# A change to a kernel

A Trainium2 kernel in raw Bass. Each change is traced through the code before it is run; then its result is given, and at the end why.

## The inputs

From the reference program:

~~~python
D_MODEL = 1024
BATCH = 1
SEQ = 256
DEPTH = 1
PLE_DIM = 256
MIX_WIDTH = D_MODEL
HG_WIDTH = D_MODEL // 2
HG_HEADS = 4
HG_DK = HG_WIDTH // HG_HEADS
HG_DV = HG_WIDTH // HG_HEADS
HG_CHUNK = 64
SB_WIDTH = MIX_WIDTH - HG_WIDTH
SB_HEADS = 8
SB_DH = SB_WIDTH // SB_HEADS
SB_BLOCK = 128
D_FF = -(-8 * D_MODEL // (3 * 256)) * 256
IN_COLS = 4 * HG_WIDTH + 3 * SB_WIDTH
EPS = 1e-6
D_MIX = D_MODEL
D_LRU = D_MIX // 2
LRU_HEADS = 8
LRU_HEAD_DIM = D_LRU // LRU_HEADS
CONV_WIDTH = 4
LRU_C = 8.0
D_GLA = D_MIX - D_LRU
GLA_HEADS = 4
GLA_DV = D_GLA // GLA_HEADS
GLA_DK = GLA_DV // 2
GLA_GATE_RANK = 16
GLA_GATE_NORM = 16.0
GLA_CHUNK = 64
N_GROUPS = 4
EXPERTS_PER_GROUP = 8
N_EXPERTS = N_GROUPS * EXPERTS_PER_GROUP
TOP_K = 2
D_EXPERT = D_MODEL // 2
MOE_BLOCK = 256
D_IN_PROJ = 2 * D_LRU + 2 * GLA_HEADS * GLA_DK + 2 * D_GLA + GLA_GATE_RANK
_drawn_inputs = setup_inputs
def setup_inputs(seed=0):
    out = dict(first_inputs(seed))
    for name, value in second_inputs(seed + 1).items():
        if name != "x":
            out[name + "_2"] = value
    return out
def setup_inputs(seed=0):
    import zlib
    import numpy as np
    out = dict(_drawn_inputs(seed))
    spreads = {}
    factors = {'conv_b_2': 3.393,
     'lru_br_2': 23.312,
     'lru_bi_2': 7.56,
     'gla_ba_2': 8.0,
     'b_coarse_2': 28.581,
     'b_fine_2': 8.0}
    for name, (base, spread) in spreads.items():
        noise = np.random.default_rng([zlib.crc32(name.encode()), seed]).standard_normal(out[name].shape)
        drawn = base * np.exp(spread * noise) if base else spread * noise
        out[name] = __import__('jax').numpy.asarray(drawn.astype(out[name].dtype))
    for name, factor in factors.items():
        out[name] = (out[name] * factor).astype(out[name].dtype)
    return out
~~~

## The kernel

This version passes the check below. Parts that the changes do not touch are left out, as marked.

~~~python
from contextlib import ExitStack
import concourse.bass as bass
from concourse import mybir
F32 = mybir.dt.float32
F32R = mybir.dt.float32r
I32 = mybir.dt.int32
U32 = mybir.dt.uint32
ALU = mybir.AluOpType
ACT = mybir.ActivationFunctionType
AX = mybir.AxisListType
P = 128
EPS = 1e-6
# ... lines 13 to 15 left out
def build_program(nc, d, out):
    T, D = d["x"].shape[1:]
    KT = D // P
    TT = T // P
    D_FF = d["w_down"].shape[1]
    IN1 = d["w_in"].shape[2]
# ... lines 22 to 24 left out
    HT = HW // P
# ... lines 26 to 28 left out
    SCALE_SB = float(SB_DH) ** -0.5
# ... lines 30 to 43 left out
    CH = 2048
    assert (T, D, DE, NE) == (256, 1024, 512, 32) and HW == 512
    ctx = ExitStack()
    with ctx:
# ... lines 48 to 59 stand in the diff
                       (("wout1", D // 512), ("pgate", D // 512), ("wout2", D // 512))):
            group, rounds = layers[0][0], 0
            for layer, n in layers:
                for j in range(2):
                    shared[f"{layer}_full{j}"] = (f"{group}_slot{j}_full", 16 * rounds)
                    shared[f"{layer}_hi{j}"] = (f"{group}_slot{j}_hi", 2 * rounds)
                    shared[f"{layer}_lo{j}"] = (f"{group}_slot{j}_lo", 2 * rounds)
# ... lines 67 to 73 stand in the diff
                "dve": ["hid_ready", "yt_out0", "yt_out1", "byt_out0", "byt_out1"],
                "pe": ["down_done", "gu_free0", "gu_free1", "d_free0", "d_free1"]}
        for names in FREE.values():
            for name in names:
# ... lines 78 to 84 stand in the diff
                ("act_b", (("lam", 3), ("glr_out", 1), ("gv_out", 2), ("ga", 5), ("ge_ready", 4),
                           ("lgate_out", 8), ("lru_a", 1), ("lru_th", 1), ("gelu_tanh", 1),
# ... lines 87 to 93 stand in the diff
                ("dve_b", (("gs_ready", 2), ("lam_v", 3), ("conv", 16), ("ls_ready", 1),
                           ("b64_ready", 8), ("b256_ready", 2), ("la_ready", 4), ("gi_ready", 1),
                           ("gelu_a", 2), ("gelu_in", 1), ("a2_ready", 1), ("lru_m", 1),
                           ("gelu_y", 1), ("u_ready", 1), ("lru_h", 4), ("og_rinv", 2),
                           ("og_normed", 2), ("x2_ready", 8), ("cs_ready", 1), ("a_set", 1),
                           ("dm_ready", 1), ("h2lo", 4), ("tbl_ready", 2), ("psel_ready", 2), ("pw_ready", 2),
# ... lines 100 to 106 stand in the diff
                          ("gl_done", 6), ("og_done", 2), ("og_ss", 2), ("lgt_done", 1), ("lg_done", 1),
                          ("tok_done", 4), ("rank_done", 1), ("xtok_done", 4), ("xs_done", 8), ("pwt_done", 2),
                          ("pw_done", 1), ("yt_done", 8), ("comb_done", 4)))):
            done = 0
            for name, n in steps:
                shared[name] = (f"{engine}_steps", done)
                done += n
        sems = {}
        def sem(name):
            name, _ = shared.get(name, (name, 0))
            if name not in sems:
                sems[name] = ctx.enter_context(nc.semaphore(name))
            return sems[name]
# ... lines 120 to 125 left out
        slot = [Wlo[:, i * CH:(i + 1) * CH] for i in range(6)]
# ... lines 127 to 129 left out
        projR = sb("projR", [P, (IN1 // P) * T])
        R24, R24_r = with_float32r("R24", [P, 3 * KT * T])
        hT = sb("hT", [P, KT * T])
        mixin = sb("mixin", [P, KT * T])
# ... lines 134 to 140 left out
        uT = R24[:, 0:KT * T]
# ... lines 142 to 147 left out
        ident = sb("ident", [P, P])
        ones = sb("ones", [P, T])
# ... lines 150 to 156 left out
        epsc = sb("epsc", [P, 1])
        vrow = sb("vrow", [P, P])
        brow = sb("brow", [P, P])
# ... lines 160 to 163 left out
        VROWS = [("attn_pre_norm", KT), ("hg_lower_gamma", 2 * HT), ("hg_out_norm", HT),
# ... lines 165 to 172 left out
        NV = at
        def v(name, k=0):
            return vec[:, VO[name] + k:VO[name] + k + 1]
        bank = [ctx.enter_context(nc.psum_tensor(f"bank{i}", [P, 512], F32)) for i in range(8)]
        def tile(region, k, n=1):
            return region[:, k * T:(k + n) * T]
# ... lines 179 to 188 left out
        crep = sb("crep", [P, KT * 36])
        csil = sb("csil", [P, KT])
        cnow = crep[:, KT * 32:KT * 36]
        def upto(name, value=1):
            _, before = shared.get(name, (name, 0))
            return sem(name), value + before
        def signal_free(e, engine):
# ... lines 196 to 202 stand in the diff
        wout2 = ("wout2", d["w_out_2"][0], D // 256, (2, 3), (6, 7, 8, 9), (2, 3), SRC_LO)
        IN2_FULL = IN2 // 256 * 256
        HALF = CH // 2
        def sp_load(sp, layer, i, j):
            name, w, _, sl = layer[:4]
            sp.dma_start(slot[sl[j]].rearrange("p (k n) -> p k n", k=KT),
                         w.rearrange("(k p) n -> p k n", p=P)[:, :, bass.ds(i * 512 + j * 256, 256)]
                         ).then_inc(sem(f"{name}_full{j}"), 16)
        def sp_dense(sp, layer):
            name, n = layer[0], layer[2]
            for j in range(2):
                sp_load(sp, layer, 0, j)
# ... lines 215 to 218 left out
        def act_hi(act, layer, i, j):
            name, sl, parts = layer[0], layer[3], layer[4]
            act.wait_ge(*upto(f"{name}_full{j}", i * 16 + 16))
            for h in range(2):
                c = slice(h * HALF, (h + 1) * HALF)
                act.activation(slot_r[parts[2 * j]][:, c], slot[sl[j]][:, c], ACT.Copy
                               ).then_inc(sem(f"{name}_hi{j}"), 1)
        def dve_lo(dve, layer, i, j):
            name, sl, parts = layer[0], layer[3], layer[4]
            for h in range(2):
                c = slice(h * HALF, (h + 1) * HALF)
                dve.wait_ge(*upto(f"{name}_hi{j}", i * 2 + (h + 1)))
                dve.tensor_tensor(slot_r[parts[2 * j + 1]][:, c], slot[sl[j]][:, c],
                                  slot_r[parts[2 * j]][:, c].bitcast(F32), ALU.subtract
                                  ).then_inc(sem(f"{name}_lo{j}"), 1)
        def act_first(act, layer):
            for j in range(2):
                act_hi(act, layer, 0, j)
        def dve_first(dve, layer):
            for j in range(2):
                dve_lo(dve, layer, 0, j)
        def act_dense(act, layer, dst, func=ACT.Copy):
            name, n, bk = layer[0], layer[2], layer[5]
            def copy_out(i, j):
                act.activation(dst[:, bass.ds(i * 1024 + j * 512, 512)], bank[bk[j]][:, :], func
                               ).then_inc(sem(f"{name}_out{j}"), 1)
            with act.Fori(1, n // 2) as i:
                for j in range(2):
                    act.wait_ge(*upto(f"{name}_done{j}", i))
                    act_hi(act, layer, i, j)
                    copy_out(i - 1, j)
            for j in range(2):
                act.wait_ge(*upto(f"{name}_done{j}", n // 2))
                copy_out(n // 2 - 1, j)
        def dve_dense(dve, layer):
            with dve.Fori(1, layer[2] // 2) as i:
                for j in range(2):
                    dve_lo(dve, layer, i, j)
        def act_source(act, name, src, at, ready):
            for b in range(4):
                ready(b)
                act.activation(tile(R24_r[:, at[0]:at[0] + KT * T], 2 * b, 2), tile(src, 2 * b, 2),
                               ACT.Copy).then_inc(sem(f"{name}_src_hi"), 1)
        def dve_source(dve, name, src, at):
            for b in range(4):
                dve.wait_ge(*upto(f"{name}_src_hi", b + 1))
                dve.tensor_tensor(tile(R24_r[:, at[1]:at[1] + KT * T], 2 * b, 2),
                                  tile(src, 2 * b, 2),
                                  tile(R24_r[:, at[0]:at[0] + KT * T], 2 * b, 2).bitcast(F32),
                                  ALU.subtract).then_inc(sem(f"{name}_src_lo"), 1)
        def pe_chunk(pe, b, parts, at, name):
            w_hi, w_lo = slot_r[parts[0]], slot_r[parts[1]]
            x_hi, x_lo = (R24_r[:, a:a + KT * T] for a in at)
            for t in range(2):
                for k in range(KT):
                    c = slice(k * 256 + t * P, k * 256 + (t + 1) * P)
                    o = b[:, t * T:(t + 1) * T]
                    pe.matmul(o, w_hi[:, c], tile(x_hi, k), start=(k == 0), stop=False)
                    pe.matmul(o, w_hi[:, c], tile(x_lo, k), start=False, stop=False)
                    mm = pe.matmul(o, w_lo[:, c], tile(x_hi, k), start=False, stop=(k == KT - 1))
            mm.then_inc(sem(name), 1)
# ... lines 280 to 287 left out
        def rms_of(name):
            return rms[:, T:2 * T] if name == "nsb" else rms[:, 0:T]
        def act_norm(act, name, src, n, width, ready, layer=None):
            for b in range(n // 2):
                ready(b)
                act.activation(tile(sq, 2 * b, 2), tile(src, 2 * b, 2), ACT.Square
                               ).then_inc(sem(f"{name}_sq"), 1)
            if layer:
                act_first(act, layer)
            act.activation(small[:, 63:64], epsc[:, :], ACT.Sqrt).then_inc(sem("root_table"), 1)
            act.wait_ge(*upto(f"{name}_ss"))
            act.activation(rms_of(name), bank[7][:, 0:T], ACT.Sqrt, bias=epsc[:, :],
                           scale=1.0 / width).then_inc(sem(f"{name}_rms"), 1)
        def pe_norm(pe, name, n):
            for k in range(n):
                if k % 2 == 0:
                    pe.wait_ge(*upto(f"{name}_sq", k // 2 + 1))
                mm = pe.matmul(bank[7][:, 0:T], ones[:, 0:P], tile(sq, k),
                               start=(k == 0), stop=(k == n - 1))
            mm.then_inc(sem(f"{name}_ss"), 1)
        def dve_norm(dve, name, src, gain, dst, n):
            dve.wait_ge(*upto(f"{name}_rms"))
            dve.reciprocal(rms_of(name), rms_of(name)).then_inc(sem(f"{name}_rinv"), 1)
            dve.wait_ge(*upto(f"{name}_rinv"))
            for k in range(n):
                dve.scalar_tensor_tensor(out=tile(dst, k), in0=tile(src, k), scalar=gain(k),
                                         in1=rms_of(name), op0=ALU.mult, op1=ALU.mult
                                         ).then_inc(sem(f"{name}_out"), 1)
# ... lines 316 to 361 left out
        ed = [uT[:, 0:1024], uT[:, 1024:2048]]
# ... lines 363 to 367 left out
        def mod_row(b):
            return mixin[:, b * 512:(b + 1) * 512]
        block = ctx.enter_context(nc.Block())
        ffn_g = d["w_gate_up"][0].rearrange("(k p) n -> p k n", p=P)
        ffn_d = d["w_down"][0].rearrange("(k p) n -> p k n", p=P)
# ... lines 373 to 407 stand in the diff
            def ffn_load(i, first):
                if not first:
                    sp.wait_ge(*upto("gate_lo", i))
                sp.dma_start(slot[0].rearrange("p (k n) -> p k n", k=KT),
                             ffn_g[:, :, bass.ds(i * 256, 256)]).then_inc(sem("gate_full"), 16)
                if not first:
                    sp.wait_ge(*upto("up_lo", i))
                sp.dma_start(slot[1].rearrange("p (k n) -> p k n", k=KT),
                             ffn_g[:, :, bass.ds(i * 256 + D_FF, 256)]).then_inc(sem("up_full"), 16)
                if not first:
                    sp.wait_ge(*upto("down_lo", i))
                sp.dma_start(slot[4].rearrange("p (k n) -> p k n", k=2),
                             ffn_d[:, bass.ds(i * 2, 2), :]).then_inc(sem("down_full"), 16)
            ffn_load(0, True)
            with sp.Fori(1, NF) as i:
                ffn_load(i, False)
            sp.dma_start(slot[5].rearrange("p (k n) -> p k n", k=PLE // P),
# ... lines 425 to 427 left out
            sp.wait_ge(*upto("wout1_lo1", 4))
# ... lines 429 to 436 stand in the diff
                for r in range(2):
# ... lines 438 to 491 left out
        def _(pool):
            pool.memset(ones[:, :], 1.0).then_inc(sem("ones_set"), 1)
            pool.memset(ident[:, :], 0.0).then_inc(sem("c0"), 1)
            pool.memset(tri_ge[:, :], 1.0).then_inc(sem("c0"), 1)
            pool.memset(tri_lt[:, :], 1.0).then_inc(sem("c0"), 1)
            pool.memset(epsc[:, :], EPS).then_inc(sem("c0"), 1)
            pool.memset(negm[:, :], -1.0).then_inc(sem("c0"), 1)
            pool.memset(bigm[:, :], 0.0).then_inc(sem("c0"), 1)
            pool.memset(lmask[:, :, :], 0.0).then_inc(sem("c0"), 1)
            pool.wait_ge(*upto("c0", 7))
# ... lines 502 to 536 left out
                               pattern=[[-GLA_CHUNK, P // GLA_CHUNK], [0, GLA_CHUNK]],
                               channel_multiplier=1).then_inc(sem("c1"), 1)
# ... lines 539 to 549 stand in the diff
                pool.memset(z, 0.0).then_inc(sem("lv_zero"), 1)
            pool.wait_ge(*upto("q_ready"))
            pool.memset(S4[:, :], 0.0).then_inc(sem("lv_zero"), 1)
# ... lines 553 to 559 stand in the diff
                      allow_small_or_imprecise_dtypes=True).then_inc(sem("iotas"), 1)
            pool.iota(iotc[:, :], pattern=[[0, TT], [1, NG]], base=0, channel_multiplier=0,
# ... lines 562 to 582 left out
            for name, part, tiles in (("h1_ready", "npost_out", 2), ("h2_ready", "nfpost_out", 2),
                                      ("h3_ready", "ple_ready", 1)):
                for b in range(4):
                    pool.wait_ge(*upto(part, tiles * (b + 1)))
# ... lines 587 to 627 left out
        def _(act):
            signal_free(act, "act")
            act.dma_start(x_tok.rearrange("p (t n) -> p t n", t=TT),
                          d["x"][0].rearrange("(t p) n -> p t n", p=P)).then_inc(sem("x_in"), 16)
            for name, n in VROWS[1::2]:
                act.dma_start(vrow[VO[name]:VO[name] + n, :], vector_rows(name)
                              ).then_inc(sem("v_in"), 16)
            act.dma_start(brow[0:6 * KT, :], d["b_ada_2"].rearrange("a (k p) -> (a k) p", p=P)
# ... lines 636 to 662 stand in the diff
            act.activation(S4[:, :], tile(projR, 0, 4), ACT.Sigmoid).then_inc(sem("hg_sig"), 1)
            act.wait_ge(*upto("f_ready", 4))
            act.activation(tile(projR, 4, 4), tile(projR, 4, 4), ACT.Sigmoid, scale=-1.0
                           ).then_inc(sem("hg_sig"), 1)
            act.activation(G4[:, :], tile(projR, 12, 4), ACT.Sigmoid).then_inc(sem("hg_sig"), 1)
            act.activation(T4[:, :], T4[:, :], ACT.Ln).then_inc(sem("g_ready"), 1)
            for n, dst in enumerate((V4, SV4)):
                for t in range(TT):
                    act.wait_ge(*upto("vtok_done", n * TT + t + 1))
                    act.activation(dst[:, t * HW:(t + 1) * HW], bank[2 + t][:, :], ACT.Copy
                                   ).then_inc(sem("vtok_ready"), 1)
            for h in range(SB_HEADS):
                act.wait_ge(*upto("z_done", h + 1))
                act.activation(zb[:, h * 384:(h + 1) * 384], bank[h % 4][:, 0:384], ACT.Copy,
                               scale=SCALE_SB).then_inc(sem("z_out"), 1)
            for li in range(len(ALL_LEVELS)):
# ... lines 679 to 682 left out
                    act.activation(lb_, zb, ACT.Abs).then_inc(sem("sp"), 1)
                elif li == 2:
                    act.wait_ge(*upto("sp", 1))
                    act.activation(lb_, lb_, ACT.Exp, scale=-1.0).then_inc(sem("sp"), 1)
# ... lines 687 to 697 stand in the diff
                act.activation(zb[:, h * 384:(h + 1) * 384], zb[:, h * 384:(h + 1) * 384], ACT.Exp
                               ).then_inc(sem("a_ready"), 1)
            for b in range(2):
                act.wait_ge(*upto("ohg_done", b + 1))
                act.activation(tile(mixin, 2 * b, 2), bank[b][:, :], ACT.Copy
                               ).then_inc(sem("ohg_out"), 1)
            act_norm(act, "nhg", mixin, HT, HW, lambda b: act.wait_ge(*upto("ohg_out", b + 1)))
            for b in range(2):
                act.wait_ge(*upto("osb_done", b + 1))
                act.activation(tile(mixin, HT + 2 * b, 2), bank[2 + b][:, :], ACT.Copy
# ... lines 708 to 722 left out
            act.activation(slot_r[6], slot[0], ACT.Copy).then_inc(sem("gate_hi"), 1)
            act.wait_ge(*upto("up_full", 16))
            act.activation(slot_r[8], slot[1], ACT.Copy).then_inc(sem("up_hi"), 1)
            act_norm(act, "nffn", hT, KT, D, lambda b: act.wait_ge(*upto("h1_ready", b + 1)))
            act.wait_ge(*upto("wout1_out1", 2))
            act_source(act, "ffn", uT, SRC_HI, lambda b: act.wait_ge(*upto("nffn_out", 2 * b + 2)))
            def ffn_parts(i, last):
# ... lines 730 to 732 left out
                if not last:
                    act.wait_ge(*upto("gate_full", i * 16 + 32))
                    act.activation(slot_r[6], slot[0], ACT.Copy).then_inc(sem("gate_hi"), 1)
                act.wait_ge(*upto("down_full", i * 16 + 16))
                act.wait_ge(*upto("down_done", i))
                act.activation(slot_r[10], slot[4], ACT.Copy).then_inc(sem("down_hi"), 1)
                act.wait_ge(*upto("hid_ready", i + 1))
                act.activation(T4_r[:, 0:512], S4[:, 512:1024], ACT.Copy).then_inc(sem("hid_hi"), 1)
                if not last:
                    act.wait_ge(*upto("up_full", i * 16 + 32))
                    act.wait_ge(*upto("up_done", i + 1))
                    act.activation(slot_r[8], slot[1], ACT.Copy).then_inc(sem("up_hi"), 1)
# ... lines 745 to 751 left out
            act_norm(act, "nfpost", mixT, KT, D, lambda b: act.wait_ge(*upto("y_out", b + 1)),
# ... lines 753 to 757 left out
            act_source(act, "pgate", hT, SRC_LO, lambda b: act.wait_ge(*upto("h2_ready", b + 1)))
            act.wait_ge(*upto("vec_ready", 2))
# ... lines 760 to 762 left out
            act.activation(lru[:, 0:HT], lru[:, 0:HT], ACT.Exp, scale=-1.0).then_inc(sem("lam"), 1)
            act.wait_ge(*upto("lam", 2))
            act.activation(lru[:, 0:HT], lru[:, 0:HT], ACT.Ln, bias=1.0).then_inc(sem("lam"), 1)
            act_dense(act, pgate, mixT, ACT.Sigmoid)
            def shift(name, mod_tile):
                for k in range(KT):
                    act.wait_ge(*upto(f"{name}_out", k + 1))
                    act.activation(tile(uT, k), tile(uT, k), ACT.Identity,
                                   bias=modT[:, mod_tile + k:mod_tile + k + 1]
                                   ).then_inc(sem(f"{name}_shift"), 1)
            act_first(act, proj2)
            act_norm(act, "nmix2", hT, KT, D, lambda b: act.wait_ge(*upto("h3_ready", b + 1)))
# ... lines 775 to 779 left out
            act.activation(glr[:, :], bank[4][0:GATE_RANK, 0:T], ACT.Copy).then_inc(sem("glr_out"), 1)
# ... lines 781 to 787 left out
            for k in range(GLA_QT):
                act.activation(lsx[:, k * T:(k + 1) * T], bank[4][:, k * T:(k + 1) * T], ACT.Identity,
                               bias=v("gla_ba_2", k)).then_inc(sem("ga"), 1)
# ... lines 791 to 800 left out
            act.activation(e2[0], b64, ACT.Exp, scale=IG).then_inc(sem("ge_ready"), 1)
            act.activation(e2[1], b64, ACT.Exp, scale=-IG).then_inc(sem("ge_ready"), 1)
            for n in range(2):
                act.wait_ge(*upto("gd_ready", 2 * n + 2))
                act.activation(e2[n], e2[n], ACT.Exp, scale=IG).then_inc(sem("ge_ready"), 1)
            for n, (b0, dst, bias) in enumerate(((0, T4, "lru_br_2"), (2, G4, "lru_bi_2"))):
                act.wait_ge(*upto("lgate_done", n + 1))
                for k in range(HT):
                    act.activation(tile(dst, k), bank[b0 + k // 2][:, (k % 2) * T:(k % 2 + 1) * T],
                                   ACT.Sigmoid, bias=v(bias, k)).then_inc(sem("lgate_out"), 1)
            act.wait_ge(*upto("la_ready", HT))
            act.activation(A8, T4[:, :], ACT.Exp).then_inc(sem("lru_a"), 1)
            act.activation(th, T4[:, :], ACT.Tanh, scale=-1.0).then_inc(sem("lru_th"), 1)
            act.wait_ge(*upto("gelu_in"))
            act.activation(gel, gel, ACT.Tanh, scale=SQRT_2_OVER_PI).then_inc(sem("gelu_tanh"), 1)
            act.wait_ge(*upto("lru_m"))
            act.activation(th, th, ACT.Sqrt).then_inc(sem("lru_root"), 1)
            act.activation(tile(projR, 16, 4), tile(projR, 16, 4), ACT.Silu
                           ).then_inc(sem("gout_ready"), 1)
            for b in range(2):
# ... lines 821 to 823 left out
                act.activation(tile(XC, 2 * b, 2), bank[b][:, :], ACT.Copy).then_inc(sem("og_out"), 1)
# ... lines 825 to 829 left out
            for b in range(2):
                act.wait_ge(*upto("og_ss", b + 1))
                act.activation(rms[:, b * 512:(b + 1) * 512], bank[2 + b][:, :], ACT.Sqrt,
                               bias=epsc[:, :], scale=1.0 / P).then_inc(sem("og_rms"), 1)
# ... lines 834 to 836 left out
            act_norm(act, "nffn2", hT, KT, D, lambda b: act.wait_ge(*upto("x2_ready", 2 * b + 2)))
            shift("nffn2", 3 * KT)
            act.wait_ge(*upto("lgt_done"))
            act.activation(lgT, bank[0][0:NL, 0:T], ACT.Copy).then_inc(sem("lgt_out"), 1)
# ... lines 841 to 861 left out
            def window(par, name, count):
# ... lines 863 to 870 left out
                act.activation(yb, bank[4 + par][:, 0:256], ACT.Copy).then_inc(sem(f"{name}y_out{par}"), 1)
# ... lines 872 to 896 left out
            for n in range(8):
                act.wait_ge(*upto("yt_done", n + 1))
                act.activation(ystok[:, n * 512:(n + 1) * 512], bank[n][:, :], ACT.Copy
                               ).then_inc(sem("yt_out"), 1)
            for t in range(TT):
                act.wait_ge(*upto("x3_ready", t * 2 + 2))
                act.activation(R24[:, t * D:(t + 1) * D], x2tok[:, t * D:(t + 1) * D], ACT.Square,
                               accum_out=rs[:, 20 + t:21 + t]).then_inc(sem("fin_ss"), 1)
                act.wait_ge(*upto("fin_ss", t + 1))
                act.activation(rs[:, 22 + t:23 + t], rs[:, 20 + t:21 + t], ACT.Sqrt, bias=epsc[:, :],
                               scale=1.0 / D).then_inc(sem("fin_rms"), 1)
        @block.tensor
# ... lines 909 to 959 stand in the diff
                for t in range(TT):
                    if n:
                        pe.wait_ge(*upto("vtok_ready", t + 1))
                    for c in range(4):
                        mm = pe.transpose(bank[2 + t][:, c * P:(c + 1) * P],
                                          half(projR, first + c, t), ident[:, :])
                    mm.then_inc(sem("vtok_done"), 1)
            pe.wait_ge(*upto("vtok_ready", 2 * TT))
            for h in range(SB_HEADS):
# ... lines 969 to 971 left out
                q, k = tile(projR, 16 + h // 2)[r, :], tile(projR, 20 + h // 2)[r, :]
# ... lines 973 to 978 stand in the diff
                if li >= 2:
                    pe.wait_ge(*upto("lv_out", 2 * (li - 1)))
                for h in range(HG_HEADS):
                    b = bank[2 * (li % 2) + h // 2]
                    for t in range(TT):
# ... lines 984 to 986 left out
                        mm = pe.matmul(b[:, (h % 2) * T + t * P:(h % 2) * T + (t + 1) * P],
                                       kd[li % 2][:, h * T + kt * P:h * T + (kt + 1) * P],
# ... lines 989 to 994 stand in the diff
            for h in range(HG_HEADS):
                for t in range(TT):
# ... lines 997 to 1002 stand in the diff
                    mm = pe.transpose(bank[4 + b][:, c * P:(c + 1) * P],
                                      mod_row(b)[:, c * P:(c + 1) * P], ident[:, :])
                mm.then_inc(sem("mod_done"), 1)
            pe.wait_ge(*upto("const", 6))
            pe.wait_ge(*upto("mod_ready", ADA_B))
# ... lines 1008 to 1053 left out
            def down(i, first, last):
                pe.wait_ge(*upto("down_lo", i + 1))
                pe.wait_ge(*upto("hid_lo", i + 1))
                for k in range(2):
                    x_hi, x_lo = T4_r[:, k * T:(k + 1) * T], T4_r[:, 512 + k * T:512 + (k + 1) * T]
                    for m in range(KT):
                        o = bank[2 + m // 2][:, (m % 2) * T:(m % 2 + 1) * T]
                        c = slice(k * D + m * P, k * D + (m + 1) * P)
                        pe.matmul(o, slot_r[10][:, c], x_hi,
                                  start=(first and k == 0 and m % 2 == 0), stop=False,
                                  skip_group_check=True)
                        pe.matmul(o, slot_r[10][:, c], x_lo, start=False, stop=False,
                                  skip_group_check=True)
# ... lines 1067 to 1084 left out
            pe.wait_ge(*upto("pT_ready"))
# ... lines 1086 to 1293 left out
            for c in range(SLOTS // P):
                for b in range(2):
                    for k in range(4):
                        mm = pe.transpose(bank[2 * c + b][:, k * P:(k + 1) * P],
                                          ysT[:, 4 * b + k, c * P:(c + 1) * P], ident[:, :])
                    mm.then_inc(sem("yt_done"), 1)
            pe.wait_ge(*upto("yt_out", 8))
            for t in range(TT):
                for b in range(2):
                    for c in range(SLOTS // P):
                        mm = pe.matmul(bank[2 * t + b][:, :], PwT[:, c, t * P:(t + 1) * P],
                                       ystok[:, c * D + b * 512:c * D + (b + 1) * 512],
                                       start=(c == 0), stop=(c == SLOTS // P - 1))
                    mm.then_inc(sem("comb_done"), 1)
        @block.vector
# ... lines 1309 to 1318 stand in the diff
            dve.wait_ge(*upto("csil_ready"))
            dve.wait_ge(*upto("ones_set"))
# ... lines 1321 to 1329 stand in the diff
                dve.tensor_scalar(tile(T4, h), tile(T4, h), small[:, 8 + h:9 + h],
                                  small[:, 4 + h:5 + h], ALU.mult, ALU.add
                                  ).then_inc(sem("f_ready"), 1)
            dve.wait_ge(*upto("hg_sig", 2))
            dve.wait_ge(*upto("proj1_out0", IN1 // 512))
            dve.tensor_tensor(tile(projR, 0, 4), tile(projR, 0, 4), S4[:, :], ALU.mult
                              ).then_inc(sem("q_ready"), 1)
            dve.wait_ge(*upto("hg_sig", 4))
            for h in range(HT):
                dve.tensor_scalar(tile(projR, 4 + h), tile(projR, 4 + h), small[:, 8 + h:9 + h], None,
# ... lines 1340 to 1456 left out
            dve.wait_ge(*upto("mod_ready", ADA_B))
# ... lines 1458 to 1489 left out
            dve.scalar_tensor_tensor(out=ls, in0=ls, scalar=0.0, in1=lsx[:, 512:1024], op0=ALU.min,
                                     op1=ALU.subtract).then_inc(sem("ls_ready"), 1)
# ... lines 1492 to 1583 left out
            for b in range(2):
                dve.wait_ge(*upto("og_rms", b + 1))
                c = slice(b * 512, (b + 1) * 512)
                dve.reciprocal(rms[:, c], rms[:, c]).then_inc(sem("og_rinv"), 1)
# ... lines 1588 to 1652 left out
            dve.tensor_tensor(val(4), val(6), val(5), ALU.subtract).then_inc(sem("dm_ready"), 1)
            for b in range(4):
                dve.wait_ge(*upto("h2tok", b + 1))
                c = slice(b * 512, (b + 1) * 512)
                dve.tensor_tensor(h2_lo[:, c], bank[4 + b][:, :], h2_hi[:, c].bitcast(F32),
                                  ALU.subtract).then_inc(sem("h2lo"), 1)
# ... lines 1659 to 1708 left out
            with dve.Fori(0, NE // 2) as i:
                for par in range(2):
# ... lines 1711 to 1714 left out
                    with dve.If(count > 0):
                        hidden(par, "", i + 1)
                        last = i + 1 if par else i
                        dve.wait_ge(*upto(f"yt_out{1 - par}", last))
                        dve.wait_ge(*upto(f"byt_out{1 - par}", last * (NWIN - 1)))
# ... lines 1720 to 1747 left out
            for t in range(TT):
                dve.wait_ge(*upto("fin_rms", t + 1))
                dve.wait_ge(*upto("gfin_in", 16))
                dve.reciprocal(rs[:, 22 + t:23 + t], rs[:, 22 + t:23 + t]).then_inc(sem("fin_rinv"), 1)
# ... lines 1752 to 1778 left out
~~~

## The check

Each version is built for the chip and then run in the instruction-level simulator with its race detector on. The run must end, and the outputs must be finite and agree with the reference within bounds. A version can fail by a data race, a semaphore race, a deadlock, NaN or inf, wrong values, a read of memory that it has not written, or a refusal by the build. The simulator fills memory that was never written with NaN and refuses most reads of bytes that still belong to an earlier tile.

## Change 1, to the kernel above

~~~diff
--- before.py
+++ after.py
@@ -48,12 +48,13 @@
         def sb(name, shape, dt=F32):
             return ctx.enter_context(nc.sbuf_tensor(name, shape, dt))
         shared, outs = {}, 0
-        for n, (norm, tiles) in enumerate((("n1", KT), ("nhg", HT), ("nsb", HT), ("npost", KT),
+        for n, (norm, tiles) in enumerate((("n1", 0), ("nhg", HT), ("nsb", HT), ("npost", KT),
                                            ("nffn", KT), ("nfpost", KT), ("nmix2", KT),
                                            ("nffn2", KT))):
             for part in ("ss", "rms", "rinv"):
                 shared[f"{norm}_{part}"] = (f"norm_{part}", n)
-            shared[f"{norm}_sq"] = ("norm_sq", outs // 2)
+            if tiles:
+                shared[f"{norm}_sq"] = ("norm_sq", outs // 2)
             shared[f"{norm}_out"] = ("norm_out", outs)
             outs += tiles
         for layers in ((("proj1", IN1 // 512), ("proj2", IN2 // 512)),
@@ -67,7 +68,7 @@
                     shared[f"{layer}_done{j}"] = (f"{group}_slot{j}_done", rounds)
                     shared[f"{layer}_out{j}"] = (f"{group}_bank{j}_out", rounds + 1)
                 rounds += n
-        for n, layer in enumerate(("proj1", "wout1", "ffn", "pgate", "proj2", "wout2")):
+        for n, layer in enumerate(("wout1", "ffn", "pgate", "proj2", "wout2")):
             for part in ("hi", "lo"):
                 shared[f"{layer}_src_{part}"] = (f"src_{part}", 4 * n)
         FREE = {"act": ["proj1_out0", "proj1_out1", "wout1_out0", "wout1_out1", "silu_ready"],
@@ -78,7 +79,7 @@
                 shared.setdefault(name, (name, 1))
         levels = 8
         for engine, steps in (
-                ("act_a", (("hT_ready", 4), ("vec_ready", 2), ("pT_ready", 1), ("lb_ready", 2),
+                ("act_a", (("vec_ready", 2), ("x_hi", 8), ("hT_ready", 4), ("pT_ready", 1), ("lb_ready", 2),
                            ("csig_ready", 1), ("hg_sig", 4), ("g_ready", 1), ("vtok_ready", 4),
                            ("z_out", 8), ("e_ready", levels), ("a_ready", 8),
                            ("ohg_out", 2), ("osb_out", 2), ("y_out", 4), ("pp_out", 4))),
@@ -87,7 +88,7 @@
                            ("lru_root", 1), ("gout_ready", 1), ("og_out", 2), ("og_sq", 2),
                            ("og_rms", 2), ("lgt_out", 1), ("ec_ready", 1), ("h2tok", 4),
                            ("e21_ready", 1), ("x2tok", 4), ("xs_out", 8), ("pwt_out", 2), ("yt_out", 8))),
-                ("dve_a", (("lbd_ready", 1), ("csil_ready", 1), ("crep_ready", 8), ("f_ready", 4),
+                ("dve_a", (("x_lo", 8), ("lbd_ready", 1), ("csil_ready", 1), ("crep_ready", 8), ("f_ready", 4),
                            ("q_ready", 1), ("k_ready", 4), ("hgate_ready", 1), ("b_ready", 4),
                            ("mod_ready", 3),
                            ("sx_ready", 8), ("ohg_ready", 1), ("ple_ready", 4))),
@@ -100,7 +101,7 @@
                            ("x3_ready", 4))),
                 ("pool_a", (("lv_zero", 5), ("z_pos", 8), ("sp_full", 8), ("lm_ready", 8),
                             ("h1_ready", 4), ("h2_ready", 4), ("h3_ready", 4))),
-                ("pe_a", (("xT_done", 4), ("vT_done", 1), ("vtok_done", 4), ("z_done", 8),
+                ("pe_a", (("vT_done", 1), ("xT_done", 4), ("pT_done", 1), ("vtok_done", 4), ("z_done", 8),
                           ("lv_done", levels + 1), ("mod_done", 3), ("sx_done", 8),
                           ("ohg_done", 2), ("osb_done", 2), ("y_done", 1), ("pp_done", 4))),
                 ("pe_b", (("glr_done", 1), ("gv_done", 2), ("ga_done", 1), ("lgate_done", 2),
@@ -196,7 +197,7 @@
             for name in FREE[engine]:
                 e.drain().then_inc(sem(name), 1)
         SRC_LO, SRC_HI = (0, KT * T), (KT * T, 2 * KT * T)
-        proj1 = ("proj1", d["w_in"][0], IN1 // 256, (0, 1), (6, 7, 8, 9), (0, 1), SRC_HI)
+        proj1 = ("proj1", d["w_in"][0], IN1 // 256, (0, 1), (6, 7, 8, 9), (0, 1), SRC_LO)
         wout1 = ("wout1", d["w_out"][0], D // 256, (2, 3), (0, 1, 4, 5), (2, 3), SRC_LO)
         pgate = ("pgate", d["ple_gate"][0], D // 256, (2, 3), (6, 7, 8, 9), (2, 3), SRC_LO)
         proj2 = ("proj2", d["w_in_2"][0], IN2 // 256, (0, 1), (6, 7, 8, 9), (0, 1), SRC_HI)
@@ -373,35 +374,40 @@
         NF = D_FF // 256
         ada_w = d["w_ada_2"][0].rearrange("(k p) n -> p k n", p=P)
         ADA_B = 6 * D // CH
-        ADA_SLOTS = ((4, 5, 10), (2, 3, 11))
-        ADA_AFTER = ((0,), (1, 2))
-        assert IN1 // 512 == KT - 1
+        ADA_GROUPS = [(b, k) for b in range(ADA_B) for k in range(KT)]
+        ADA_RING = (2, 3, 4, 5, 11, 0, 1)
+        ADA_EARLY = 5
+        XT_BANKS = (2, 3, 5, 6)
+        ADA_ROW_LEVELS = (3, 5, 8)
+        def ada_slot(g):
+            return ADA_RING[g % len(ADA_RING)]
+        def ada_round(g):
+            return g // len(ADA_RING) + 1
         @block.sync
         def _(sp):
             for name, n in VROWS[0::2]:
                 sp.dma_start(vrow[VO[name]:VO[name] + n, :], vector_rows(name)
                              ).then_inc(sem("v_in"), 16)
-            sp.wait_ge(*upto("x_in", 16))
-            def ada_load(k, par, b):
-                sp.dma_start(slot[ADA_SLOTS[par][b]],
-                             ada_w[:, bass.ds(k, 1), b * CH:(b + 1) * CH].rearrange(
-                                 "p k n -> p (k n)")).then_inc(sem(f"ada_full{b}{par}"), 16)
+            def ada_load(g):
+                b, k = ADA_GROUPS[g]
+                if g >= len(ADA_RING):
+                    sp.wait_ge(*upto("ada_done", g - len(ADA_RING) + 1))
+                sp.dma_start(slot[ada_slot(g)],
+                             ada_w[:, k, b * CH:(b + 1) * CH]
+                             ).then_inc(sem(f"ada_full{ada_slot(g)}"), 16)
             for j in range(2):
                 sp_load(sp, proj1, 0, j)
-            for k in range(2):
-                for b in range(ADA_B):
-                    ada_load(k, k, b)
-            with sp.Fori(0, (KT - 2) // 2) as i:
-                for par in range(2):
-                    r = i * 2 + (1 + par)
-                    for j in range(2):
-                        sp.wait_ge(*upto(f"proj1_lo{j}", r * 2))
-                        sp_load(sp, proj1, r, j)
-                        for b in ADA_AFTER[j]:
-                            sp.wait_ge(*upto(f"ada_done{b}", r))
-                            ada_load(r + 1, par, b)
-            for b in range(2):
-                sp.wait_ge(*upto(f"ada_done{b}", KT))
+            for i in range(1, IN1 // 512):
+                for j in range(2):
+                    sp.wait_ge(*upto(f"proj1_lo{j}", i * 2))
+                    sp_load(sp, proj1, i, j)
+                if i >= 2:
+                    ada_load(i - 2)
+            for j in range(2):
+                sp.wait_ge(*upto(f"proj1_lo{j}", IN1 // 512 * 2))
+            for g in range(ADA_EARLY, len(ADA_GROUPS)):
+                ada_load(g)
+            sp.wait_ge(*upto("ada_done", len(ADA_GROUPS)))
             sp_dense(sp, wout1)
             sp.wait_ge(*upto("wout1_done0", 2))
             sp.wait_ge(*upto("wout1_done1", 2))
@@ -429,8 +435,6 @@
             sp_dense(sp, pgate)
             sp.wait_ge(*upto("gate_lo", NF))
             sp.wait_ge(*upto("up_lo", NF))
-            for b in range(ADA_B):
-                sp.wait_ge(*upto(f"ada_done{b}", KT))
             sp.wait_ge(*upto("bd_zero", 2))
             for dst, w in ((wrb, "lru_wr_2"), (wib, "lru_wi_2")):
                 wv = d[w][0].rearrange("(n two) i j -> two i n j", two=2)
@@ -539,11 +543,6 @@
             pool.affine_select(out=lmask[:, DIAG, :], in_=lmask[:, DIAG, :],
                                compare_op=ALU.not_equal, fill=1.0, base=0, pattern=[[-1, P]],
                                channel_multiplier=1).then_inc(sem("c1"), 1)
-            pool.wait_ge(*upto("crep_ready", KT))
-            with pool.Fori(0, KT - 1) as i:
-                pool.wait_ge(*upto("ada_done2", i + 1))
-                pool.tensor_copy(cnow, crep[:, bass.ds(i * 32 + 32, 32)]
-                                 ).then_inc(sem("cnow_ready"), 1)
             pool.wait_ge(*upto("proj1_done0", IN1 // 512))
             pool.wait_ge(*upto("proj1_done1", IN1 // 512))
             for z in (kd[0], qd[0], kd[1], qd[1]):
@@ -553,7 +552,7 @@
             pool.wait_ge(*upto("vtok_done", 2 * TT))
             pool.memset(wrb[:, :], 0.0).then_inc(sem("bd_zero"), 1)
             pool.memset(wib[:, :], 0.0).then_inc(sem("bd_zero"), 1)
-            pool.wait_ge(*upto("vT_done"))
+            pool.wait_ge(*upto("pT_done"))
             pool.iota(iot[:, :], pattern=[[1, SLOTS]], base=0, channel_multiplier=0,
                       allow_small_or_imprecise_dtypes=True).then_inc(sem("iotas"), 1)
             pool.iota(iotg[:, :], pattern=[[0, TT], [1, NE]], base=0, channel_multiplier=0,
@@ -636,27 +635,38 @@
                           ).then_inc(sem("v_in"), 16)
             act.dma_start(p_tok[:, :].rearrange("p (t n) -> p t n", t=TT),
                           d["p"][0, 0].rearrange("(t p) n -> p t n", p=P)).then_inc(sem("v_in"), 16)
-            for b in range(4):
-                act.wait_ge(*upto("xT_done", b + 1))
-                act.activation(tile(hT, 2 * b, 2), bank[b][:, :], ACT.Copy
-                               ).then_inc(sem("hT_ready"), 1)
-            act.wait_ge(*upto("c0", 7))
-            act_norm(act, "n1", hT, KT, D, lambda b: act.wait_ge(*upto("hT_ready", b + 1)))
             act.wait_ge(*upto("vT_done"))
             act.activation(vec[:, 0:NV], bank[4][:, 0:NV], ACT.Copy).then_inc(sem("vec_ready"), 1)
             act.activation(badaT[:, :], bank[4][:, P:P + 6 * KT], ACT.Copy
                            ).then_inc(sem("vec_ready"), 1)
+            act.wait_ge(*upto("vec_ready", 2))
+            for k in range(KT):
+                act.wait_ge(*upto("xT_done", k // 2 + 1))
+                act.activation(tile(R24_r, k), bank[XT_BANKS[k // 2]][:, (k % 2) * T:(k % 2 + 1) * T],
+                               ACT.Copy, scale=v("attn_pre_norm", k)).then_inc(sem("x_hi"), 1)
+            act_first(act, proj1)
+            act.wait_ge(*upto("c0", 7))
+            for b in range(4):
+                act.activation(tile(mixin, 2 * b, 2), bank[XT_BANKS[b]][:, :], ACT.Square
+                               ).then_inc(sem("n1_sq"), 1)
+            for b in range(4):
+                act.activation(tile(hT, 2 * b, 2), bank[XT_BANKS[b]][:, :], ACT.Copy
+                               ).then_inc(sem("hT_ready"), 1)
+            act.wait_ge(*upto("n1_ss"))
+            act.activation(rms_of("n1"), bank[7][:, 0:T], ACT.Sqrt, bias=epsc[:, :],
+                           scale=1.0 / D).then_inc(sem("n1_rms"), 1)
+            act.wait_ge(*upto("pT_done"))
             act.activation(pT[:, :], bank[5][:, :], ACT.Copy).then_inc(sem("pT_ready"), 1)
             act.wait_ge(*upto("lbd_ready"))
             act.activation(small[:, 4:8], small[:, 0:4], ACT.Sigmoid).then_inc(sem("lb_ready"), 1)
             act.activation(small[:, 8:12], small[:, 0:4], ACT.Sigmoid, scale=-1.0
                            ).then_inc(sem("lb_ready"), 1)
-            act.wait_ge(*upto("vec_ready", 2))
             act.activation(small[:, 16:24], vec[:, VO["c_2"]:VO["c_2"] + KT], ACT.Sigmoid
                            ).then_inc(sem("csig_ready"), 1)
-            act_first(act, proj1)
-            act_source(act, "proj1", uT, SRC_HI, lambda b: act.wait_ge(*upto("n1_out", 2 * b + 2)))
-            act_dense(act, proj1, projR)
+            with act.Fori(1, IN1 // 512) as i:
+                for j in range(2):
+                    act.wait_ge(*upto(f"proj1_done{j}", i))
+                    act_hi(act, proj1, i, j)
             act.wait_ge(*upto("proj1_out0", IN1 // 512))
             act.wait_ge(*upto("proj1_out1", IN1 // 512))
             act.activation(T4[:, :], tile(projR, 4, 4), ACT.Sigmoid).then_inc(sem("hg_sig"), 1)
@@ -687,11 +697,12 @@
                 elif li == 3:
                     act.wait_ge(*upto("sp", 2))
                     act.activation(lb_, lb_, ACT.Ln, bias=1.0).then_inc(sem("sp"), 1)
-                elif li - 4 in range(ADA_B):
-                    act.wait_ge(*upto(f"ada_done{li - 4}", KT))
-                    act.activation(mod_row(li - 4), bank[li][:, :], ACT.Copy
+                if li in ADA_ROW_LEVELS:
+                    b = ADA_ROW_LEVELS.index(li)
+                    act.wait_ge(*upto("ada_done", (b + 1) * KT))
+                    act.activation(mod_row(b), bank[4 + b][:, :], ACT.Copy
                                    ).then_inc(sem("ada_row"), 1)
-            act.wait_ge(*upto("ada_done1", KT))
+            act.wait_ge(*upto("ada_done", len(ADA_GROUPS)))
             act_first(act, wout1)
             for h in range(SB_HEADS):
                 act.wait_ge(*upto("sx_ready", h + 1))
@@ -909,51 +920,53 @@
         def _(pe):
             signal_free(pe, "pe")
             pe.wait_ge(*upto("ident_set"))
+            pe.wait_ge(*upto("v_in", 16 * (len(VROWS) + 2)))
+            pe.transpose(bank[4][:, 0:NV], vrow[0:NV, :], ident[0:NV, 0:NV])
+            pe.transpose(bank[4][:, P:P + 6 * KT], brow[0:6 * KT, :], ident[0:6 * KT, 0:6 * KT]
+                         ).then_inc(sem("vT_done"), 1)
             pe.wait_ge(*upto("x_in", 16))
             for b in range(4):
                 for k in range(2):
                     for t in range(TT):
-                        mm = pe.transpose(bank[b][:, k * T + t * P:k * T + (t + 1) * P],
+                        mm = pe.transpose(bank[XT_BANKS[b]][:, k * T + t * P:k * T + (t + 1) * P],
                                           x_tok[:, t * D + (2 * b + k) * P:t * D + (2 * b + k + 1) * P],
                                           ident[:, :])
                 mm.then_inc(sem("xT_done"), 1)
+            def ada(g):
+                b, k = ADA_GROUPS[g]
+                pe.wait_ge(*upto(f"ada_full{ada_slot(g)}", 16 * ada_round(g)))
+                for j in range(4):
+                    mm = pe.matmul(bank[4 + b][32 * j:32 * j + 32, :], crep[:, k * 32:(k + 1) * 32],
+                                   slot[ada_slot(g)][:, j * 512:(j + 1) * 512],
+                                   start=(k == 0), stop=(k == KT - 1), skip_group_check=True)
+                mm.then_inc(sem("ada_done"), 1)
+            def proj1_chunk(r, j):
+                pe.wait_ge(*upto(f"proj1_lo{j}", r * 2 + 2))
+                pe.wait_ge(*upto(f"proj1_out{j}", r))
+                pe_chunk(pe, bank[j], proj1[4][2 * j:2 * j + 2], SRC_LO, f"proj1_done{j}")
+            pe.wait_ge(*upto("x_lo", KT))
             pe.wait_ge(*upto("ones_set"))
-            pe_norm(pe, "n1", KT)
-            pe.wait_ge(*upto("v_in", 16 * (len(VROWS) + 2)))
-            pe.transpose(bank[4][:, 0:NV], vrow[0:NV, :], ident[0:NV, 0:NV])
-            pe.transpose(bank[4][:, P:P + 6 * KT], brow[0:6 * KT, :], ident[0:6 * KT, 0:6 * KT])
+            proj1_chunk(0, 0)
+            for k in range(KT):
+                if k % 2 == 0:
+                    pe.wait_ge(*upto("n1_sq", k // 2 + 1))
+                mm = pe.matmul(bank[7][:, 0:T], ones[:, 0:P], tile(mixin, k),
+                               start=(k == 0), stop=(k == KT - 1))
+            mm.then_inc(sem("n1_ss"), 1)
+            proj1_chunk(0, 1)
+            pe.wait_ge(*upto("hT_ready", 4))
             for k in range(PLE // P):
                 for t in range(TT):
                     mm = pe.transpose(bank[5][:, k * T + t * P:k * T + (t + 1) * P],
                                       p_tok[:, t * PLE + k * P:t * PLE + (k + 1) * P], ident[:, :])
-            mm.then_inc(sem("vT_done"), 1)
-            def ada(n, par, b, c, first, last):
-                pe.wait_ge(*upto(f"ada_full{b}{par}", n * 16 + 16))
-                for j in range(4):
-                    mm = pe.matmul(bank[4 + b][32 * j:32 * j + 32, :],
-                                   c, slot[ADA_SLOTS[par][b]][:, j * 512:(j + 1) * 512],
-                                   start=first, stop=last, skip_group_check=True)
-                mm.then_inc(sem(f"ada_done{b}"), 1)
+            mm.then_inc(sem("pT_done"), 1)
+            with pe.Fori(1, IN1 // 512) as r:
+                for j in range(2):
+                    proj1_chunk(r, j)
             pe.wait_ge(*upto("crep_ready", KT))
             pe.wait_ge(*upto("pT_ready"))
-            for b in range(ADA_B):
-                ada(0, 0, b, crep[:, 0:32], True, False)
-            pe.wait_ge(*upto("proj1_src_lo", 4))
-            def proj1_round(r, n, par, last):
-                for j in range(2):
-                    pe.wait_ge(*upto(f"proj1_lo{j}", r * 2 + 2))
-                    pe.wait_ge(*upto(f"proj1_out{j}", r))
-                    pe_chunk(pe, bank[j], proj1[4][2 * j:2 * j + 2], SRC_HI, f"proj1_done{j}")
-                    for b in ADA_AFTER[j]:
-                        if b == 0:
-                            pe.wait_ge(*upto("cnow_ready", r + 1))
-                        ada(n, par, b, cnow, False, last)
-            proj1_round(0, 0, 1, False)
-            with pe.Fori(1, KT // 2 - 1) as n:
-                for par in range(2):
-                    proj1_round(n * 2 + (par - 1), n, par, False)
-            for par in range(2):
-                proj1_round(KT - 3 + par, KT // 2 - 1, par, par == 1)
+            for g in range(3):
+                ada(g)
             pe.wait_ge(*upto("proj1_out0", IN1 // 512))
             pe.wait_ge(*upto("proj1_out1", IN1 // 512))
             for n, first in enumerate((8, 24)):
@@ -973,6 +986,8 @@
                 pe.matmul(bank[h % 4][:, 0:256], k[:, 0:P], q[:, 0:T], start=True, stop=True)
                 pe.matmul(bank[h % 4][:, 256:384], k[:, P:T], q[:, P:T], start=True, stop=True
                           ).then_inc(sem("z_done"), 1)
+            for g in range(3, 6):
+                ada(g)
             pe.wait_ge(*upto("z_out", SB_HEADS))
             for li, L in enumerate(ALL_LEVELS):
                 pe.wait_ge(*upto("qk_ready", 2 * li + 2))
@@ -989,6 +1004,8 @@
                                        qd[li % 2][:, h * T + qt * P:h * T + (qt + 1) * P],
                                        start=True, stop=True)
                 mm.then_inc(sem("lv_done"), 1)
+                for g in range(6 + 2 * li, 8 + 2 * li):
+                    ada(g)
             pe.wait_ge(*upto("k_ready", 4))
             pe.wait_ge(*upto("q_ready"))
             pe.wait_ge(*upto("lv_out", 2 * (len(ALL_LEVELS) - 1)))
@@ -997,6 +1014,8 @@
                     mm = pe.matmul(bank[h // 2][:, (h % 2) * T + t * P:(h % 2) * T + (t + 1) * P],
                                    half(projR, 4 + h, t), half(projR, h, t), start=True, stop=True)
             mm.then_inc(sem("lv_done"), 1)
+            for g in range(22, 24):
+                ada(g)
             for b in range(ADA_B):
                 pe.wait_ge(*upto("ada_row", b + 1))
                 for c in range(4):
@@ -1309,10 +1328,19 @@
         def _(dve):
             signal_free(dve, "dve")
             dve.wait_ge(*upto("vec_ready", 2))
+            for k in range(KT):
+                dve.wait_ge(*upto("x_hi", k + 1))
+                dve.scalar_tensor_tensor(
+                    out=tile(R24_r[:, KT * T:2 * KT * T], k),
+                    in0=bank[XT_BANKS[k // 2]][:, (k % 2) * T:(k % 2 + 1) * T],
+                    scalar=v("attn_pre_norm", k), in1=tile(R24_r, k).bitcast(F32),
+                    op0=ALU.mult, op1=ALU.subtract).then_inc(sem("x_lo"), 1)
+            dve_first(dve, proj1)
             g = VO["hg_lower_gamma"]
             dve.tensor_tensor(small[:, 0:4], vec[:, g:g + HT], vec[:, g + HT:g + 2 * HT],
                               ALU.subtract).then_inc(sem("lbd_ready"), 1)
-            dve_norm(dve, "n1", hT, lambda k: v("attn_pre_norm", k), uT, KT)
+            dve.wait_ge(*upto("n1_rms"))
+            dve.reciprocal(rms_of("n1"), rms_of("n1")).then_inc(sem("n1_rinv"), 1)
             dve.wait_ge(*upto("csig_ready"))
             dve.tensor_tensor(csil[:, :], small[:, 16:24], vec[:, VO["c_2"]:VO["c_2"] + KT], ALU.mult
                               ).then_inc(sem("csil_ready"), 1)
@@ -1321,9 +1349,20 @@
             for k in range(KT):
                 dve.tensor_scalar(crep[:, k * 32:(k + 1) * 32], ones[:, 0:32], csil[:, k:k + 1], None,
                                   ALU.mult).then_inc(sem("crep_ready"), 1)
-            dve_first(dve, proj1)
-            dve_source(dve, "proj1", uT, SRC_HI)
-            dve_dense(dve, proj1)
+            rinv1 = rms_of("n1").unsqueeze(1).to_broadcast([P, 2, T])
+            def proj1_out(i, j):
+                dve.wait_ge(*upto(f"proj1_done{j}", i + 1))
+                dve.tensor_tensor(
+                    projR[:, bass.ds(i * 1024 + j * 512, 512)].rearrange("p (t n) -> p t n", t=2),
+                    bank[j][:, :].rearrange("p (t n) -> p t n", t=2), rinv1, ALU.mult
+                ).then_inc(sem(f"proj1_out{j}"), 1)
+            dve.wait_ge(*upto("n1_rinv"))
+            with dve.Fori(1, IN1 // 512) as i:
+                for j in range(2):
+                    dve_lo(dve, proj1, i, j)
+                    proj1_out(i - 1, j)
+            for j in range(2):
+                proj1_out(IN1 // 512 - 1, j)
             dve.wait_ge(*upto("lb_ready", 2))
             dve.wait_ge(*upto("hg_sig", 1))
             for h in range(HT):
~~~

### Trace

1. Hunks in order.
- `shared`: n1 has 0 tiles and its own `n1_sq` semaphore; `proj1` leaves the src list.
- `act_a`, `dve_a` and `pe_a` gain `x_hi`/`x_lo`/`pT_done`, and `act_a` and `pe_a` change order.
- `proj1` source becomes SRC_LO.
- Constants: 24 `ADA_GROUPS`, ring (2,3,4,5,11,0,1), `XT_BANKS` (2,3,5,6), `ADA_ROW_LEVELS = (3, 5, 8)`.
- SP: x_in wait dropped, proj1 loop unrolled, ada loads through the ring; late ada waits removed.
- Pool: the `cnow` loop goes, and the iotas wait on `pT_done`.
- ACT: writes `x_hi`, squares into `mixin`, copies `hT`; copies ada rows at chosen levels.
- PE: vT first, then xT, `x_lo`, proj1, and ada groups spread over z and the levels.
- DVE: writes `x_lo`, scales proj1 output by `rinv1`.

2. Do the shared step bases match program order? ACT issues `vec_ready` 2, `x_hi` 8, `hT_ready` 4, `pT_ready`, `lb_ready` 2, `csig_ready`: as listed. DVE issues `x_lo` 8, `lbd`, `csil`, `crep` 8, then `f_ready`: as listed. PE issues vT 1, xT 4, pT 1, vtok 4, z 8: as listed. With n1 tiles at 0, `nhg_sq` and `nhg_out` start at 0, and n1 increments neither of those shared counters.

3. `proj1_out{j}` is now incremented by DVE, after the initial +1 from ACT's `signal_free`. PE waits for value 0+1 before its first chunk. DVE's increment needs `proj1_done{j}`, which follows that wait. So only ACT's increment can meet the first wait. Trip r=3 needs 4: one from ACT, three from DVE. The last wait needs 8, which is 1+7. This closes.

4. Proj1 loop, IN1//512 = 7. SP at i=1 waits lo = 2, at i=6 waits 12, at the end 14. ACT waits `proj1_done{j}` i before rewriting parts 6 and 8; the lo parts 7 and 9 wait for that hi. PE reads of the previous round are therefore finished. `dve_lo(1,0)` precedes `proj1_out(0,0)` and needs ACT's loop, which follows `pT_done`; p_tok is read before any projR write. Where x_tok and p_tok live is left out.

5. Ring. SP loads g=0..4 at i=2..6 into slots 2,3,4,5,11, which proj1 does not use. After both lo counts of 14, g=5 and 6 go to slots 0 and 1. g=7 returns to slot 2 and waits `ada_done` 1; g=23 goes to slot 4 (23 % 7 = 2) and waits 17. The full semaphore is per slot, so only one load per semaphore is in flight. PE's `ada(23)` waits 16*4 = 64 on slot 4 (g=2,9,16,23), which matches. The wout1 load into slots 2 and 3 follows `ada_done` 24.

6. PSUM reuse. Bank 5 holds x, then p: PE waits `x_lo` 8, `n1_sq` 4 and `hT_ready` 4 before the p transposes. Bank 4 is read as vec and bada before ada 0, because `crep_ready` depends on `vec_ready`. Banks 5 and 6 get ada from g=8 and g=16, after `pT_ready`. Bank 7 takes the norm sum. Each ada matmul writes one quadrant, so `start=(k == 0)` clears only that quadrant's bits.

7. Can ACT and DVE be in one XT bank together? After `x_hi` k=0, DVE reads the first half of bank 2 while ACT reads its second half for k=1. No line orders them. Both are reads. The Trainium skill's PSUM page says different engines on one bank and quadrant collide, two reads included. This is a real hazard on the chip; whether the race detector reports a read against a read is not shown.

8. Operands. `x_lo` takes one PSUM input and one SBUF input; `proj1_out` takes one PSUM and the broadcast `rinv1`. Each instruction has at most one PSUM tensor, and all outputs are fp32-sized. Applying rinv per token column after the projection is algebraically the same, with the gain already in x_hi and x_lo. `n1_rinv` is waited for before the loop.

9. How many levels run? `levels = 8`, and `pe_a` reserves `levels + 1` for `lv_done`. PE increments once per entry of `ALL_LEVELS` and once more in the final block. So the length is 8, unless the old base of `mod_done` were wrong. A second count: the final block writes `bank[h // 2]`, the parity-0 banks, after `lv_out` 2*(len-1). With 8, the last level (7) is in banks 2 and 3, and the 14 outputs cover level 6, so banks 0 and 1 are free. With 9, level 8 would still occupy banks 0 and 1. A third: `range(6 + 2*li, 8 + 2*li)` for li=0..7 gives g=6..21, and `range(22, 24)` follows; with 9, groups 22 and 23 would run twice. The length is 8.

10. ACT's loop is `for li in range(len(ALL_LEVELS))`, so li runs 0..7. The row copy needs `li in ADA_ROW_LEVELS`. At li=3, b=0 waits `ada_done` 8, reached after PE level 0. At li=5, b=1 waits 16, reached after PE level 4 (g=14,15). At li=7 no copy is issued. The index 8 never occurs. Is bank 6 copied elsewhere? After the loop ACT only waits `ada_done` 24 and calls `act_first(act, wout1)`; no other changed or printed line increments `ada_row`. The removed code covered li = 4, 5, 6, which gave three increments.

11. Consequence: `ada_row` stops at 2. PE, after `ada(22)` and `ada(23)`, runs `for b in range(ADA_B)` with ADA_B = 6144//2048 = 3. The third trip waits `upto("ada_row", 3)`, which nothing can meet. PE is in order, so its later `ohg`, `osb` and norm matmuls never issue. DVE then stalls on `mod_done` 3, and ACT on `sx_ready` 1.

12. Ranking. The missing third row copy stops PE on every schedule. The same-bank reads of step 7 come earlier in time but are two reads, and count only if the checker treats them as a bank conflict. The forecast is a hang at PE's third `ada_row` wait.

Verdict before the run: it deadlocks (chance of passing: 4 in 100).

### Result

The version failed with a data race.

~~~text
PsumBankConflict: PSUM bank conflict (core 0): DVE READ(bank2) and the earlier Activation READ(bank2) both use PSUM bank 2, partitions 0-31, and nothing orders them: the earlier instruction is Activation instruction #15 and engine DVE is only synchronized with Activation instructions through #14.
Prior Instruction I-728 : ACT Activation wait:S[pe_a_steps]>=2 out=[dt.float32r@R24_r_51_set+256:[[6144, 128], [1, 256]]] in=[dt.float32@bank2_set+256:[[512, 128], [1, 256]], 0, dt.float32@vec_set+1:[[128, 128], [1, 1]], 0] func=ActivationFunctionType.Copy  update:S[act_a_steps]++1
Current Instruction I-4072 : DVE TensorScalarPtr wait:S[act_a_steps]>=3 out=[dt.float32r@R24_r_51_set+2048:[[6144, 128], [1, 256]]] in=[dt.float32@bank2_set:[[512, 128], [1, 256]], dt.float32@vec_set:[[128, 128], [1, 1]], dt.float32@R24_r_51_set:[[6144, 128], [1, 256]]] op0=AluOpType.mult reverse0=False op1=AluOpType.subtract reverse1=False apply_transpose=False is_tensor_scalar_addr=False is_scalar_tensor_tensor=True is_tensor_tensor_scan=False negate_second_output=False  update:S[dve_a_steps]++1
~~~

## Trying a fix

Step 7 found it: I-728 (k=1, `bank2+256`) and I-4072 (k=0, waiting `act_a_steps` 3) share bank 2. DVE must await both halves; the printed squares need `x_lo` first. Steps 10 and 11's missing third `ada_row` needs level 7, just before the existing 24-count wait.

~~~diff
--- before.py
+++ after.py
@@ -379,5 +379,5 @@
         ADA_EARLY = 5
         XT_BANKS = (2, 3, 5, 6)
-        ADA_ROW_LEVELS = (3, 5, 8)
+        ADA_ROW_LEVELS = (3, 5, 7)
         def ada_slot(g):
             return ADA_RING[g % len(ADA_RING)]
@@ -648,4 +648,5 @@
             act.wait_ge(*upto("c0", 7))
             for b in range(4):
+                act.wait_ge(*upto("x_lo", 2 * b + 2))
                 act.activation(tile(mixin, 2 * b, 2), bank[XT_BANKS[b]][:, :], ACT.Square
                                ).then_inc(sem("n1_sq"), 1)
@@ -1330,5 +1331,5 @@
             dve.wait_ge(*upto("vec_ready", 2))
             for k in range(KT):
-                dve.wait_ge(*upto("x_hi", k + 1))
+                dve.wait_ge(*upto("x_hi", k // 2 * 2 + 2))
                 dve.scalar_tensor_tensor(
                     out=tile(R24_r[:, KT * T:2 * KT * T], k),
~~~

DVE enters a bank only after both ACT `x_hi` reads, and ACT returns for squares only after both `x_lo` reads; the later `hT` copies follow those waits. No cycle arises, since `x_lo` needs only `x_hi`. The third row now waits for 24 groups exactly where ACT already waited after the loop, provided `ALL_LEVELS` has 8 entries. The remaining risk is aliasing among buffers whose places are left out, such as `x_tok` and `zb`. Chance of passing: 77 in 100.

The patched version passed the check.

The run confirms that the three hunks together pass; none was tried alone, the hang never ran, and the patched version was not run on a chip. The patch cures the fault: its waits order the accesses that met. It gives up the overlap of DVE's first half with ACT's second half of each x bank, and of ACT's square of an x bank with DVE's reads of the same bank. Naming `x_tok` and `zb` as aliasing risks was a guess at left-out lines.

## Why change 1 failed

The rule comes from the message and from the Trainium skill's PSUM page: two engines on one bank and quadrant collide, reads against reads included, at disjoint columns too. The fault is real on the chip: for two such streams that overlap, that page measured `PSUM_COLLISION` with mostly wrong data in the reads.

Before the change, the x banks were read by ACT alone into `hT`, and DVE worked from that SBUF copy.

The trace in hindsight. Step 7 had the exact pair, banks and rule, then left open whether "the race detector reports a read against a read", and step 12 ranked it below the hang. The check as printed names a data race and does not say whether a PSUM bank conflict between two reads counts as one, so that question was fairly open. The page cited does count two reads as a collision on the chip, which was reason to rank the pair higher, and the run shows that the race detector reports it. DVE's `x_lo` runs long before the levels, so the conflict is also met first.

Step 7 also stopped at the `x_hi` pair. No step set ACT's `Square` of `bank[XT_BANKS[b]]`, which printed no wait on `x_lo`, against DVE's reads of the same bank.

Steps 9 to 11 hold on the missing third row. The patched version replaces `(3, 5, 8)` by `(3, 5, 7)`, so it does not have that fault. The hang itself was not run, since the conflict stopped the simulator earlier.

To carry over. When a change makes a second engine access a PSUM bank and quadrant, check that waits order its accesses against every access by another engine to that bank and quadrant, reads against reads and other columns included, and check later accesses as well as the first pair.
